# A change to a kernel

A Trainium2 kernel in raw Bass. Each change is traced through the code before it is run; then its result is given, and at the end why.

## The inputs

From the reference program:

~~~python
D_MODEL = 1024
BATCH = 1
SEQ = 512
DEPTH = 1
PLE_DIM = 256
EPS = 1e-6
GM_WIDTH = 512
GM_GROUPS = 8
GM_CHUNK = 128
HG_HEADS = 4
HG_KEY = 128
HG_VAL = 128
HG_CHUNK = 64
HG_KW = HG_HEADS * HG_KEY
HG_VW = HG_HEADS * HG_VAL
IN_SPLITS = [GM_WIDTH, GM_WIDTH, HG_KW, HG_KW, HG_VW, HG_VW, D_MODEL, D_MODEL]
IN_COLS = sum(IN_SPLITS)
N_GROUPS = 4
EXP_PER_GROUP = 8
N_EXPERTS = N_GROUPS * EXP_PER_GROUP
TOP_K = 2
D_EXPERT = 512
MOE_BLOCK = 128
CHUNK = 64
Q_BLOCK = 128
SB_HEADS = 8
SB_HEAD_DIM = 64
SB_WIDTH = SB_HEADS * SB_HEAD_DIM
GLA_HEADS = 4
GLA_KEY_WIDTH = D_MODEL // 2
GLA_VALUE_WIDTH = D_MODEL
GLA_DK = GLA_KEY_WIDTH // GLA_HEADS
GLA_DV = GLA_VALUE_WIDTH // GLA_HEADS
GLA_GATE_RANK = 16
GLA_GATE_TAU = 16.0
D_FF = 4 * D_MODEL
SPLIT_SIZES = (SB_WIDTH, SB_WIDTH, SB_WIDTH,
               GLA_KEY_WIDTH, GLA_KEY_WIDTH, GLA_VALUE_WIDTH, GLA_VALUE_WIDTH, GLA_GATE_RANK,
               D_MODEL, D_MODEL)
_drawn_inputs = setup_inputs
def setup_inputs(seed=0):
    out = dict(first_inputs(seed))
    for name, value in second_inputs(seed + 1).items():
        if name != "x":
            out[name + "_2"] = value
    return out
def setup_inputs(seed=0):
    import zlib
    import numpy as np
    out = dict(_drawn_inputs(seed))
    spreads = {}
    factors = {'gm_ln_g': 8.0,
     'gm_ln_b': 27.722,
     'hg_lb_param': 4.399,
     'g_ple': 5.382,
     'norm_mix_2': 3.531,
     'b_gate_up_2': 3.983,
     'gla_norm_2': 21.502,
     'norm_mlp_2': 10.646,
     'norm_final_2': 8.046}
    for name, (base, spread) in spreads.items():
        noise = np.random.default_rng([zlib.crc32(name.encode()), seed]).standard_normal(out[name].shape)
        drawn = base * np.exp(spread * noise) if base else spread * noise
        out[name] = __import__('jax').numpy.asarray(drawn.astype(out[name].dtype))
    for name, factor in factors.items():
        out[name] = (out[name] * factor).astype(out[name].dtype)
    return out
~~~

## The kernel

This version passes the check below. Parts that the changes do not touch are left out, as marked.

~~~python
from contextlib import ExitStack
import concourse.bass as bass
from concourse import mybir
ALU = mybir.AluOpType
ACT = mybir.ActivationFunctionType
F32 = mybir.dt.float32
F32R = mybir.dt.float32r
I32 = mybir.dt.int32
AX = mybir.AxisListType
ds = bass.ds
P = 128
EPS = 1e-6
HUGE = 3.0e38
class Gemm:
    def __init__(self, after, units, chunks, taker, ktiles=4):
        self.taker, self.after = taker, after
# ... lines 17 to 22 left out
class Chain:
    def __init__(self, eng, sem):
        self.eng, self.sem, self.n = eng, sem, 0
# ... lines 26 to 29 left out
    def settle(self):
        self.eng.wait_ge(self.sem, self.n if self.turn is None else self.turn * self.per + self.n)
# ... lines 32 to 37 left out
def two_blocks(nc, A, out):
    T, D = A["x"].shape[1:]
    NT, KT = T // P, D // P
# ... lines 41 to 51 left out
    SBH, SBD = 8, 64
# ... lines 53 to 84 left out
    for _ in range(HALVES):
# ... lines 86 to 90 left out
    with ctx:
# ... lines 92 to 96 left out
        def sem(name):
            return ctx.enter_context(nc.semaphore(name))
# ... lines 99 to 108 left out
        ident = small("ident", [P, P])
# ... lines 110 to 148 left out
        act_lo = at("act_lo", 21, [P, KT, T], F32R)
# ... lines 150 to 154 left out
        xn_at = {n: at(f"xn_{n}", page, [P, NT, D]) for n, page in xn_at.items()}
        xn_at.update({n: xn_at[2] for n in (3, 4, 5)})
        gain = at("gain", F + 48, [P, D])
        gain_4 = at("gain_4", F + 44, [P, D])
# ... lines 159 to 164 left out
        ga_fm = at("ga_fm", F + 24, [P, KT, T])
        gb_fm = at("gb_fm", F + 32, [P, KT, T])
# ... lines 167 to 183 left out
        xn_hi = at("xn_hi", 21, [P, NT, D], F32R)
        xn_lo = at("xn_lo", 41, [P, NT, D], F32R)
        xgT = at("xgT", 13, [P, KT, P])
        sel = at("sel", 15, [P, NT, P], F32R)
# ... lines 188 to 190 left out
        xg_first = at("xg_first", F + 48, [P, D])
        xg_next = at("xg_next", 35, [P, D])
        y_hi_sb = at("y_hi_sb", F + 48, [P, D], F32R)
        y_lo_sb = at("y_lo_sb", 19, [P, D], F32R)
# ... lines 195 to 199 left out
        route_f = at("route_f", 33, [P, KT, ROUTED])
        routed_T = at("routed_T", 13, [P, KT, T])
# ... lines 202 to 228 left out
        gain_2 = at("gain_2", F + 0, [P, D])
        xg_tm = at("xg_tm", F + 8, [P, NT, D])
        pg_stage = at("pg_stage", F + 4, [P, 4, 512])
        ple_tm = at("ple_tm", F + 16, [P, NT, D])
        sg_t = [at(f"sg_t{j}", F + 24 + j, [P, 512]) for j in range(4)]
        sq_tm = at("sq_tm", F + 28, [P, NT, D])
        ple_stage = at("ple_stage", 29, [P, PD // P, D])
# ... lines 236 to 238 left out
        ple_hi = at("ple_hi", 37, [P, PD // P, D], F32R)
        ple_lo = at("ple_lo", 49, [P, PD // P, D], F32R)
# ... lines 241 to 243 left out
        gv_tm = at("gv_tm", F + 12, [P, NT, D])
# ... lines 245 to 251 left out
        low_f = at("low_f", F + 20, [P, KT, P])
        low_hi = at("low_hi", F + 22, [P, KT, P], F32R)
        low_lo = at("low_lo", F + 24, [P, KT, P], F32R)
# ... lines 255 to 266 left out
        go_all = at("go", F + 20, [P, KT, T])
        go = [go_all[:, (n + KT // 2) % KT, :] for n in range(KT)]
# ... lines 269 to 271 left out
        gs_fm = at("gs_fm", F + 12, [P, KT, T])
        gg_fm = at("gg_fm", F + 4, [P, KT, T])
        mix_hi = at("mix_hi", F + 20, [P, KT, T], F32R)
        mix_lo = at("mix_lo", F + 28, [P, KT, T], F32R)
# ... lines 276 to 280 left out
        bank = [ctx.enter_context(nc.psum_tensor(f"bank{b}", [P, 512], F32)) for b in range(8)]
        gb, mb = bank[:4], bank[4:]
# ... lines 283 to 309 left out
        AT_YO = AT_MERGED + KT
        AT_YG = AT_YO + NH
        AT_MIX = AT_YG + KT
        merged = sem("merged")
        route_in, logits_done = sem("route_in"), sem("logits_done")
        r_expd = sem("r_expd")
        r_shift, r_pool = sem("r_shift"), sem("r_pool")
        picked, ranked, routed = sem("picked"), sem("ranked"), sem("routed")
        xn_hi_done, xn_lo_done = sem("xn_hi_done"), sem("xn_lo_done")
# ... lines 319 to 324 stand in the diff
        y_hi_out, y_lo_out = sem("y_hi_out"), sem("y_lo_out")
        spread_done, moe_added = sem("spread_done"), sem("moe_added")
        extra_in = sem("extra_in")
        ring_in = [sem(f"ring_in{j}") for j in range(6)]
# ... lines 329 to 364 left out
        SB_STEPS = NT * (SBH // 2)
        def sb_spare(n):
            return mb[1 if n % NT == 2 else 3][:, 3 * P:4 * P]
        def gla_bank(n):
# ... lines 369 to 382 stand in the diff
        def col(i):
            return slice(i, i + 1) if isinstance(i, int) else ds(i, 1)
        @block.sync
        def _(sp):
            def load_chunk(c, s, w, cols, kc, ktiles=4):
# ... lines 388 to 392 left out
                src = w[kc * 512:kc * 512 + ktiles * P, cols].rearrange("(k p) n -> p k n", p=P)
                sp.dma_start(w_stage[s][:, 0:ktiles, :], src).then_inc(w_loaded[s], 16)
            def load_unit(g, u, w, col):
                for kc in range(g.chunks):
                    c = g.chunk0 + u * g.chunks + kc
                    load_chunk(c, c % 2, w, slice(col, col + 512), kc, g.ktiles)
# ... lines 399 to 407 left out
            def load_gain(n, g):
                if n in (2, 4):
                    dst, done = (gain_2, gain_2_in) if n == 2 else (gain_4, gain_4_in)
                    sp.dma_start(dst[:, :], g.rearrange("(o d) -> o d", o=1).broadcast_to([P, D])).then_inc(done, 16)
                    return
                if n == 5:
                    sp.wait_ge(y_lo, AT_YG + KT)
                elif n:
                    sp.wait_ge(n_xn, NT * (2 if n == 3 else n))
                sp.dma_start(gain[:, :], g.rearrange("(o d) -> o d", o=1).broadcast_to([P, D]))\
# ... lines 418 to 422 left out
            for b, done in ((0, first_rows_in), (1, w_loaded[0])):
                rows = w_in[b * 2 * P:(b + 1) * 2 * P, 512:2 * 512]
                sp.dma_start(w_stage[0][:, 2 * b:2 * b + 2, :], rows.rearrange("(k p) n -> p k n", p=P)).then_inc(done, 16)
            for t in range(1, NT):
                sp.dma_start(x[:, t, :], x_dram[t]).then_inc(x_in[t], 16)
            load_chunk(1, 1, w_in, slice(512, 2 * 512), 1)
# ... lines 429 to 437 left out
            def piece_used(n, j, whole=False):
                if j < 8:
                    sp.wait_ge(up_done, n * 4 + (j // 2 + 1))
                elif j < 10 and not whole:
# ... lines 442 to 444 left out
            def load_piece(j, e0, dst=None, done=None):
# ... lines 446 to 448 left out
                if j < 8:
                    w = A["w1"] if j < 4 else A["w3"]
                    rows = w[0, ds(e, 1), :, :].rearrange("e (p k) n -> p (e k) n", k=KT)[:, 4 * h:4 * h + 4, :]
                else:
                    rows = A["w2"][0, ds(e, 1), :, :].rearrange("e (p k) n -> p (e k) n", k=4)[:, 2 * h:2 * h + 2, :]
                dst, done = (ring[j], ring_in[j // 2]) if dst is None else (dst, done)
                sp.dma_start(dst[:, :, :].rearrange("p k n -> p (k n)"), rows.rearrange("p k n -> p (k n)"))\
                    .then_inc(done, 16)
            sp.wait_ge(y_lo, AT_MERGED + KT)
# ... lines 458 to 490 left out
            load_chunk(g_pg.chunk0, 0, A["w_pg"][0], slice(0, 512), 0)
# ... lines 492 to 504 left out
            sp.dma_start(pg_stage[:, :, :], A["w_pg"][0, 512:D, 0:512].rearrange("(k p) n -> p k n", p=P))\
# ... lines 506 to 522 left out
            for s in range(2):
                sp.wait_ge(gates_stored[s], 16 * KT)
            sp.wait_ge(gl_o, KT)
            for gates, half, done in ((gs_fm, gates_dram[0:KT], sb_gate_in),
                                      (gg_fm, gates_dram[KT:2 * KT], gla_gate_in)):
                sp.dma_start(gates[:, :, :], half.rearrange("k p t -> p k t")).then_inc(done, 16)
# ... lines 529 to 541 left out
        def _(pool):
# ... lines 543 to 545 left out
            own.did(pool.memset(ident[:, :], 0.0))
# ... lines 547 to 551 left out
            pool.affine_select(out=ident[:, :], in_=ident[:, :], compare_op=ALU.not_equal, fill=1.0,
# ... lines 553 to 663 left out
        def _(act):
# ... lines 665 to 681 left out
            def sum_squares(n, t):
                own.did(act.activation(xn_at[n][:, t, :], x[:, t, :], ACT.Square, accum_out=ssq[:, t:t + 1]))
                own.settle()
                act.activation(rstd[:, t:t + 1], ssq[:, t:t + 1], ACT.Sqrt, bias=eps_col[:, 0:1],
                               scale=1.0 / D).then_inc(n_sd, 1)
# ... lines 687 to 708 left out
            def first_high(b, done):
                act.wait_ge(done, 16)
# ... lines 711 to 743 left out
            for u, (dst, func) in enumerate(((f_fm, ACT.Sigmoid), (q_fm, ACT.Silu),
# ... lines 745 to 751 left out
                prev = (dst, func)
# ... lines 753 to 781 left out
            for t in range(NT):
                scores_out(t)
                if t == 1:
                    evac_unit(g_ga.chunk1 - 1, lambda j: act.activation(ga_fm[:, 4 + j, :], gb[j][:, :], ACT.Sigmoid))
# ... lines 786 to 793 left out
            evac_unit(g_gb.chunk1 - 1, lambda j: act.activation(gb_fm[:, 4 + j, :], gb[j][:, :], ACT.Sigmoid))
# ... lines 795 to 818 left out
            def half_square(u, t, sums):
                half = slice(u * 512, (u + 1) * 512)
                return act.activation(squared[t % 3][:, :], x[:, t, half], ACT.Square, scale=float(D) ** -0.5,
# ... lines 822 to 834 left out
            def row_high(t):
                act.activation(xn_hi[:, t, :], xn_at[1][:, t, :], ACT.Copy).then_inc(xn_hi_done, 1)
# ... lines 837 to 847 left out
            root(2)
            routed_out(0)
            row_high(0)
            root(3)
# ... lines 852 to 859 stand in the diff
            act.wait_ge(r_shift, 2)
            act.activation(r_d[:, :], r_top[1][:, :], ACT.Exp).then_inc(r_expd, 1)
            def experts_act(r):
                def rows(n, first=False):
                    xg_by_row = by_row(xg_of(n, r))
                    for b in range(1 if first else 2):
                        act.wait_ge(rows_in, n * 2 + (b + 1))
# ... lines 867 to 873 stand in the diff
                                       ACT.Copy).then_inc(rows_out, 1)
                def embedding_high():
                    for b in range(2):
                        act.wait_ge(p_turned, b + 1)
                        act.activation(pT_hi[:, b, :], mb[b][:, :], ACT.Copy).then_inc(p_hi, 1)
                    act.activation(ple_hi[:, :, :], ple_stage[:, :, :], ACT.Copy).then_inc(p_hi, 1)
                def pair(i, first=False, last=False):
                    n = pair_number(i, r)
                    if last and r is None:
                        embedding_high()
                    act.wait_ge(up_done, n * 4 + 2)
                    if first and r is None:
# ... lines 886 to 890 left out
                    if not last:
                        rows(n + 1)
                    if first:
                        act.wait_ge(valued, 1 if r is None else r + 1)
                    for b in range(2):
                        act.wait_ge(down_done, n * 3 + (b + 2))
                        act.sem_inc(wait_carrier, 1)
                        act.activation(y_hi_sb[:, b * 512:(b + 1) * 512], gb[1 + b][:, :], ACT.Copy,
                                       scale=slot_gate[:, col(i)]).then_inc(y_hi_out, 1)
                rows(pair_number(0, r), first=True)
                pair(0, first=True)
# ... lines 902 to 906 left out
            with act.If(fullest > SLOTS):
                with act.Fori(1, ROUNDS) as r:
                    with act.If(fullest > r * SLOTS):
                        experts_act(r)
                        act.wait_ge(moe_added, r * (8 * PAIRS) + 8 * PAIRS)
                        act.sem_inc(wait_carrier, 1)
            def embedding_out(i):
                u, j = divmod(i, 4)
                act.wait_ge(ple_tiles, i + 1)
                act.activation(ple_tm[:, j, u * 512:(u + 1) * 512], gb[j][:, :], ACT.Copy).then_inc(out_act, 1)
# ... lines 917 to 935 left out
            for t in range(NT):
                act.activation(sq_tm[:, t, :], x[:, t, :], ACT.Square, scale=float(D) ** -0.5,
                               accum_out=ssq[:, t:t + 1]).then_inc(n_sd, 1)
            act.activation(table_col[:, :], one_col[:, :], ACT.Sigmoid)
            def gate_rows(u, j, before):
# ... lines 941 to 943 left out
                act.activation(sg_t[j][:, :], gb[j][:, :], ACT.Sigmoid, scale=rstd[:, j:j + 1]).then_inc(out_act, 1)
            def row_squares(rows, u, t, sums, junk):
                half = slice(u * 512, (u + 1) * 512)
                return act.activation(junk[:, t, half], rows[:, t, half], ACT.Square, scale=float(D) ** -0.5,
# ... lines 948 to 1000 left out
            unit(g_gv.chunk0, lambda j: act.activation(gv_tm[:, j, 0:512], gb[j][:, :], ACT.Copy))
            unit(g_gv.chunk0 + 2, lambda j: act.activation(gv_tm[:, j, 512:D], gb[j][:, :], ACT.Copy))
# ... lines 1003 to 1012 left out
            def key_tile(j):
                act.wait_ge(pe_tiles, 4 * (g_qk.chunk0 + 3) + j + 1)
                act.activation(sbk[:, j, :], gb[j][:, :], ACT.Copy).then_inc(out_act, 1)
            def gla_out(h, j):
                act.wait_ge(pe_tiles, h * 8 + (4 * (g_gla.chunk0 + 1) + j + 1))
                act.activation(g_all[:, 4 * h + j, :], gb[j][:, :], ACT.Copy).then_inc(out_act, 1)
# ... lines 1019 to 1058 left out
            def gate_unit(u):
                for j in range(4):
# ... lines 1061 to 1064 left out
                    act.activation(gate_out[n % 2][:, :], gb[j][:, :], ACT.Sigmoid).then_inc(out_act, 1)
# ... lines 1066 to 1099 left out
            for u in range(2):
# ... lines 1101 to 1104 left out
                for k in range(4 * u, 4 * u + 4):
                    act.wait_ge(yg_done, k + 1)
                    act.activation(act_hi[:, (k + 4) % KT, :], go[k], ACT.Copy).then_inc(y_hi, 1)
# ... lines 1108 to 1120 left out
            def relu_unit(h, u, chunk):
                for j in range(4):
# ... lines 1123 to 1126 left out
                    act.activation(relu_t[j][:, :], gb[j][:, :], ACT.Relu).then_inc(out_act, 1)
# ... lines 1128 to 1151 left out
        def _(dve):
# ... lines 1153 to 1169 left out
            def scale_rows(n, t):
# ... lines 1171 to 1176 left out
                dst = x if n == 3 else xn_at[n]
# ... lines 1178 to 1214 left out
            def first_low(b):
                half = slice(2 * b, 2 * b + 2)
# ... lines 1217 to 1326 left out
            def gate_tile(dst, k, j):
                return dve.tensor_tensor(dst[:, k, :], dst[:, k, :], gb[j][:, :], ALU.mult).then_inc(out_dve, 1)
# ... lines 1329 to 1355 left out
            def add_tile(u, j, width=512):
                xt = x[:, j, u * 512:(u + 1) * 512]
                return dve.tensor_tensor(xt, xt, gb[j][:, :], ALU.add)
# ... lines 1359 to 1364 left out
            def row_low(t):
                dve.wait_ge(xn_hi_done, t + 1)
                rest(xn_lo[:, t, :], xn_at[1][:, t, :], xn_hi[:, t, :]).then_inc(xn_lo_done, 1)
# ... lines 1368 to 1370 left out
            scale_rows(1, 0)
            scale_rows(1, 1)
            output_row(2, 7)
            scale_rows(1, 2)
# ... lines 1375 to 1381 stand in the diff
            dve.wait_ge(r_pool, 1)
            grp = logits[:, :, 0:NG]
            def per_token(v, n):
                return v.rearrange("p (t o) -> p t o", o=1).broadcast_to([P, NT, n])
# ... lines 1386 to 1402 left out
            for n in range(2):
                did(dve.tensor_reduce(r_top[n][:, :], r_sel[:, :, :], AX.X, ALU.max))
                first_of_max(r_pick[n], r_sel[:, :, :], r_top[n][:, :], NE, r_tmp[:, :, :])
                if n == 0:
                    did(dve.scalar_tensor_tensor(r_sel[:, :, :], r_pick[0], -HUGE, r_sel[:, :, :],
# ... lines 1408 to 1414 stand in the diff
            own.did(dve.tensor_tensor(r_rank[:, :, :], ranks, first_place[:, :].rearrange("p (o e) -> p o e", o=1)
                                      .broadcast_to([P, NT, NE]), ALU.add))
            own.settle()
            did(dve.tensor_scalar(r_hi[:, :, :], r_hi[:, :, :], SLOTS.bit_length() - 1, None, ALU.arith_shift_right))
# ... lines 1419 to 1423 left out
            def over_pair(dst):
                did(dve.tensor_reduce(dst[:, :, :].rearrange("p n e -> p (n e)"),
# ... lines 1426 to 1444 left out
            def make_sel(i, n):
                def place(c):
                    return place_in[:, c, col(i)]
                if not isinstance(n, int) or n:
                    dve.wait_ge(rows_in, n * 2)
                for t in range(NT):
                    dve.tensor_scalar(sel[:, t, :], iota_place[:, :], place(t), None, ALU.is_equal).then_inc(sel_made, 1)
                    dve.wait_ge(sel_made, n * 8 + 2 * t + 1)
                    dve.scalar_tensor_tensor(sel[:, t, :], iota_place[:, :], place(NT + t), sel[:, t, :].bitcast(F32),
                                             ALU.is_equal, ALU.add).then_inc(sel_made, 1)
            def add_spread(n, u, t, half, bank):
                dve.wait_ge(spread_done, n * 8 + (u + 1))
                xt = x[:, t, half * 512:(half + 1) * 512]
                dve.tensor_tensor(xt, xt, bank[:, :], ALU.add).then_inc(moe_added, 1)
            def experts_dve(r):
                if r is not None:
                    for places in (r_place[:, :], place_in[:, :, :]):
# ... lines 1462 to 1472 stand in the diff
                    dve.tensor_scalar(place_1h[:, n, :], iota_place[:, :], r_place[:, n:n + 1], None, ALU.is_equal)\
                        .then_inc(placed, 1)
                dve.scalar_tensor_tensor(pair_token[:, :, :], pair_gate[:, :, :], 0.0,
                                         token_col[:, :].rearrange("p (n o) -> p n o", n=1)
                                         .broadcast_to([P, 2 * NT, PAIRS]), ALU.not_equal, ALU.mult)\
                    .then_inc(placed, 1)
                def gate_up_product(n):
# ... lines 1480 to 1482 left out
                    dve.tensor_tensor(by_column, by_column, mb[3][:, :].rearrange("s (q k) -> s k q", k=4), ALU.mult)\
                        .then_inc(gated_done, 1)
# ... lines 1485 to 1488 left out
                def gatedT_copy(n):
                    dve.wait_ge(gated_turned, n + 1)
                    dve.tensor_copy(gatedT[:, :, :], gb[0][:, :].rearrange("p (k t) -> p k t", k=4))\
                        .then_inc(gatedT_out, 1)
                def outputs_low(i, n):
                    for b in range(2):
                        dve.wait_ge(y_hi_out, n * 2 + (b + 1))
                        half = slice(b * 512, (b + 1) * 512)
                        dve.scalar_tensor_tensor(y_lo_sb[:, half], gb[1 + b][:, :], slot_gate[:, col(i)],
                                                 y_hi_sb[:, half].bitcast(F32), ALU.mult, ALU.subtract)\
                            .then_inc(y_lo_out, 1)
                def pair(i, first=False):
                    n = pair_number(i, r)
                    make_sel(i + 1, n + 1)
                    gate_up_product(n)
                    if first:
# ... lines 1505 to 1518 stand in the diff
                    dve.wait_ge(p_hi, 3)
                    for b in range(2):
                        rest(pT_lo[:, b, :], mb[b][:, :], pT_hi[:, b, :]).then_inc(p_lo, 1)
                    rest(ple_lo[:, :, :], ple_stage[:, :, :], ple_hi[:, :, :]).then_inc(p_lo, 1)
                def last_pair():
                    i = PAIRS - 1
                    n = pair_number(i, r)
                    if r is None:
                        embedding_low()
# ... lines 1528 to 1534 stand in the diff
                    outputs_low(i, n)
                    dve.wait_ge(moe_added, n * 8)
                    for u, (t, half, bank) in enumerate(FINAL):
                        add_spread(n, u, t, half, bank)
                pair(0, first=True)
# ... lines 1540 to 1544 left out
            with dve.If(fullest > SLOTS):
                with dve.Fori(1, ROUNDS) as r:
                    with dve.If(fullest > r * SLOTS):
                        dve.wait_ge(moe_added, r * (8 * PAIRS))
                        experts_dve(r)
                        dve.wait_ge(moe_added, r * (8 * PAIRS) + 8 * PAIRS)
# ... lines 1551 to 1560 left out
            dve.wait_ge(moe_added, 8 * PAIRS)
# ... lines 1562 to 1574 left out
            def embed(u, j):
                half = slice(u * 512, (u + 1) * 512)
# ... lines 1577 to 1580 left out
            def final_gain(u, j):
                half = slice(u * 512, (u + 1) * 512)
# ... lines 1583 to 1668 left out
            for n in range(SB_STEPS):
# ... lines 1670 to 1681 left out
                elif t == 2:
# ... lines 1683 to 1685 left out
            def copy_scores(n):
                for t in range(NT):
                    dve.wait_ge(gl_mm, NT * n + t + 1)
                    mask = (level_mask[:, n, :] if n < LEVELS else ident[:, :].bitcast(I32))
# ... lines 1690 to 1695 left out
            def distances(n):
                b0, b1, mid = halves(la_sum, 1 << n)
                e0, e1, _ = halves(gl_e, 1 << n)
# ... lines 1699 to 1755 left out
            def gla_low(k):
                dve.wait_ge(y_hi, AT_YG + k + 1)
                rest(act_lo[:, (k + 4) % KT, :], go[k], act_hi[:, (k + 4) % KT, :]).then_inc(y_lo, 1)
# ... lines 1759 to 1794 left out
            def hidden_unit(h, u):
# ... lines 1796 to 1800 left out
                for j in range(4):
# ... lines 1802 to 1804 left out
                    dst = [hidden[:, ds(u * 4 + j, 1), :].rearrange("p o t -> p (o t)") for hidden in (hid_lo, hid_hi)]
                    rest(dst[0], relu_sq[j][:, :], dst[1]).then_inc(hid_lo_done, 1)
# ... lines 1807 to 1827 left out
        def _(pe):
            def tile_passes(g, chunk, tile, s, kc, j, fm, a_hi=act_hi, a_lo=act_lo, base=(0, 4, 8, 12),
# ... lines 1830 to 1838 left out
                cols = slice(j * P, (j + 1) * P)
# ... lines 1840 to 1869 left out
            def turn(dst, src, rows=P):
                return pe.transpose(dst, src, ident[0:rows, 0:rows])
# ... lines 1872 to 1880 left out
            def first_norm_and_product(g):
                def first(j):
# ... lines 1883 to 1885 left out
                first(0)
                turn_rows(0, 1)
                turn_rows(0, 2)
                first(1)
                turn_rows(0, 3)
                first(2)
                first(3)
# ... lines 1893 to 1917 left out
            def half_split(count):
                return lambda kc, j: j == 0 and pe.wait_ge(y_lo, count + 4 * (kc + 1))
# ... lines 1920 to 1922 left out
            for _ in range(12):
                pe.matmul(gb[3][:, 0:P], ident[:, :], ident[:, :], start=True, stop=True, skip_group_check=True)
# ... lines 1925 to 1936 left out
            for j in range(NH):
                pe.matmul(mb[j][:, :].rearrange("p (c t) -> p c t", t=P), group_sel[:, j * P:(j + 1) * P], every_chunk,
                          start=True, stop=False, skip_group_check=True)
            pe.wait_ge(v_normed, NT)
            for j in range(NH):
                for t in range(NT):
                    cols = slice(t * P, (t + 1) * P)
                    for q in range(2):
                        g = 2 * j + q
                        ins = pe.matmul(mb[j][q * GD:(q + 1) * GD, cols], v_tm[:, t, g * GD:(g + 1) * GD],
                                        w_spT[:, g, :], start=False, stop=True, skip_group_check=True)
# ... lines 1948 to 1951 left out
            for t in range(NT):
                cols = slice(t * P, (t + 1) * P)
                if t >= 2:
                    pe.wait_ge(hg_att_out, 3 * (t - 1))
                for h in range(NH):
                    ins = pe.matmul(mb[2 * (t % 2)][:, h * P:(h + 1) * P], f_fm[:, h, cols], q_fm[:, h, cols],
                                    start=True, stop=True, skip_group_check=True)
                ins.then_inc(hg_att, 1)
                for h in range(NH):
                    ins = pe.matmul(mb[2 * (t % 2) + 1][0:HC, h * P:(h + 1) * P], kend_fm[:, h, t * P:t * P + HC],
                                    q_fm[:, h, cols], start=True, stop=True, skip_group_check=True)
# ... lines 1963 to 1970 left out
            def tile_states():
                pe.wait_ge(kend_done, NT)
                for t in range(NT - 1):
                    for h in range(NH):
                        cols = slice(h * P, (h + 1) * P)
                        ins = pe.matmul(mb[t][:, cols], kend_tm[:, t, cols], i_tm[:, t, cols], start=True, stop=True,
                                        skip_group_check=True)
# ... lines 1978 to 1986 left out
            for h in range(NH):
                for t in range(NT):
                    cols = slice(t * P, (t + 1) * P)
                    ins = pe.matmul(mb[h][:, cols], i_tm[:, t, h * P:(h + 1) * P], attT[:, t, h, :], start=True,
                                    stop=(t == 0), skip_group_check=True)
                    if t:
                        ins = pe.matmul(mb[h][:, cols], s_hg[:, t - 1, h, :], q_fm[:, h, cols], start=False, stop=True,
                                        skip_group_check=True)
                ins.then_inc(hg_o, 1)
            pe.wait_ge(y_lo, NH)
            def head_squares(kc, j):
                if j == 1 and not squared:
                    squared.append(1)
                    pe.wait_ge(hg_sq, NH)
                    for h in range(NH):
                        ins = pe.matmul(mb[0][32 * h:32 * h + 32, :], ones[:, 0:32], sq_fm[:, h, :], start=True,
                                        stop=True, skip_group_check=True)
# ... lines 2004 to 2021 left out
            def logits_of(t):
                for k in range(KT):
                    if k % 4 == 0:
                        pe.wait_ge(n_hi, turned_before(1) + 2 * t + k // 4 + 1)
                    ins = pe.matmul(gb[1][:, t * ROUTED:(t + 1) * ROUTED], routed_T[:, k, t * P:(t + 1) * P],
                                    route_f[:, k, :], start=(k == 0), stop=(k == KT - 1), skip_group_check=True)
                return ins
            pe.wait_ge(route_in, 32)
            for t in range(1, NT):
# ... lines 2031 to 2037 stand in the diff
            for back in range(NT):
                ins = pe.matmul(mb[2][:, back * NE:NT * NE], (ones if back else earlier)[:, 0:P],
                                any_flat[:, 0:(NT - back) * NE], start=(back == 0), stop=(back == NT - 1),
                                skip_group_check=True)
# ... lines 2042 to 2045 left out
            for _ in range(7):
                pe.matmul(gb[0][:, 0:P], ident[:, :], ident[:, :], start=True, stop=True, skip_group_check=True)
            def experts_pe(r):
                def gather(n, first=False):
                    if not first:
                        pe.wait_ge(rows_out, n * 2)
                    elif r is not None:
                        pe.wait_ge(moe_added, n * 8)
                    def rows(part, t, b):
                        return pe.matmul(mb[b][:, :], sel[:, t, :], part[:, t, b * 512:(b + 1) * 512],
                                         start=(part is xn_hi and t == 0), stop=(part is xn_lo and t == NT - 1))
                    if first:
                        for t in range(NT):
                            pe.wait_ge(sel_made, n * 8 + 2 * t + 2)
                            if r is None:
# ... lines 2061 to 2073 stand in the diff
                            for part in (xn_hi, xn_lo):
# ... lines 2075 to 2084 stand in the diff
                def spread(n, t, half, bank):
                    half = slice(half * 512, (half + 1) * 512)
                    for part in (y_hi_sb, y_lo_sb):
                        ins = pe.matmul(bank[:, :], selT[:, t * P:(t + 1) * P], part[:, half],
                                        start=(part is y_hi_sb), stop=(part is y_lo_sb))
                    ins.then_inc(spread_done, 1)
# ... lines 2091 to 2093 left out
                def piece_in(n, k, ahead):
                    if k >= EXTRA // 2 or (isinstance(n, int) and n == 0):
                        pe.wait_ge(ring_in[k], n * 32 + 32)
                    elif ahead:
# ... lines 2098 to 2100 left out
                def gate_table():
                    pe.wait_ge(placed, 2 * NT + 1 if r is None else r * (2 * NT + 1) + 2 * NT + 1)
                    for c in range(2 * NT):
                        ins = pe.matmul(gb[1][:, 0:PAIRS], place_1h[:, c, :], pair_gate[:, c, :], start=(c == 0),
                                        stop=(c == 2 * NT - 1), skip_group_check=True)
                    for t in range(NT):
                        for c in (t, NT + t):
                            ins = pe.matmul(gb[1][:, (1 + t) * PAIRS:(2 + t) * PAIRS], place_1h[:, c, :],
                                            pair_token[:, c, :], start=(c == t), stop=(c == NT + t),
                                            skip_group_check=True)
                    ins.then_inc(tabled, 1)
                def up(n, first=False, ahead=False):
                    if not isinstance(n, int) or n > 1:
                        pe.wait_ge(moe_added, n * 8 - 8)
                    for w, dst in ((0, mb[2]), (1, mb[3])):
                        if not isinstance(n, int) or n:
                            pe.wait_ge(gated_done, n)
# ... lines 2118 to 2123 stand in the diff
                                    mine = slice(q * SLOTS, (q + 1) * SLOTS)
                                    from_extra = ahead and 2 * w + kh < EXTRA // 2
                                    weights = (extra if from_extra else ring)[4 * w + 2 * kh + q]
                                    ins = pe.matmul(dst[mine, :], xgT[:, 4 * kh + k, mine], weights[:, k, :],
                                                    start=(kh == 0 and k == 0), stop=(kh == 1 and k == 3),
                                                    skip_group_check=True)
                            ins.then_inc(up_done, 1)
                def turn_gated(n):
                    pe.wait_ge(gated_done, n + 1)
                    for k in range(4):
                        ins = turn(gb[0][:, k * P:(k + 1) * P], gated[:, k * P:(k + 1) * P])
                    ins.then_inc(gated_turned, 1)
                def down_matmul(n, k, nh, q):
                    mine = slice(q * SLOTS, (q + 1) * SLOTS)
                    return pe.matmul(gb[1 + nh][mine, :], gatedT[:, k, mine],
                                     ring[8 + 2 * (k // 2) + q][:, 2 * (k % 2) + nh, :], start=(k == 0),
# ... lines 2140 to 2165 stand in the diff
                            for nh in range(2):
                                for q in range(2):
                                    ins = down_matmul(n, k, nh, q)
                                if k == 3:
                                    ins.then_inc(down_done, 1)
                        if kh == 0:
# ... lines 2172 to 2178 left out
                def last_pair():
                    n = pair_number(PAIRS - 1, r)
                    pe.wait_ge(rows_out, n * 2 + 2)
                    if r is None:
                        turn_embedding()
                    up(n)
                    output_cut(n - 1)
                    if r is None:
                        pe.wait_ge(p_lo, 2)
# ... lines 2188 to 2197 stand in the diff
                    for kh in range(2):
                        piece_in(n, 4 + kh, False)
                    pe.wait_ge(moe_added, n * 8 - 6)
                    for nh in range(2):
# ... lines 2202 to 2205 left out
                    pe.wait_ge(selT_out, n * 4 + 4)
                    pe.wait_ge(moe_added, n * 8)
                    for u, (t, half, bank) in enumerate(FINAL):
                        if u % NT == 0:
# ... lines 2210 to 2216 stand in the diff
                with pe.Fori(2 if r is None else 1, PAIRS - 1) as i:
                    pair(i)
                last_pair()
            counts = []
            experts_pe(None)
            fullest = counts[0]
            with pe.If(fullest > SLOTS):
                with pe.Fori(1, ROUNDS) as r:
                    with pe.If(fullest > r * SLOTS):
                        experts_pe(r)
                        pe.wait_ge(moe_added, r * (8 * PAIRS) + 8 * PAIRS)
                        pe.sem_inc(wait_carrier, 1)
            def embedding_tile(i):
# ... lines 2230 to 2232 left out
                else:
                    pe.wait_ge(moe_added, 8 * (PAIRS - 1) + bank_added[j])
                cols, half = slice(j * P, (j + 1) * P), slice(u * 512, (u + 1) * 512)
                for k in range(PD // P):
                    for n, (left, right) in enumerate(((pT_hi, ple_hi), (pT_hi, ple_lo), (pT_lo, ple_hi))):
                        ins = pe.matmul(gb[j][:, :], left[:, k, cols], right[:, k, half], start=(k == 0 and n == 0),
# ... lines 2239 to 2266 left out
            for k in range(KT):
                for n, (left, right) in enumerate(((low_hi, act_hi), (low_hi, act_lo), (low_lo, act_hi))):
                    ins = pe.matmul(mb[0][:, :], left[:, k, :], right[:, k, :], start=(k == 0 and n == 0),
                                    stop=(k == KT - 1 and n == 2))
# ... lines 2271 to 2276 left out
            def scores(n):
# ... lines 2278 to 2286 left out
                for q in range(2):
                    rows = slice(q * SBD, (q + 1) * SBD)
                    pe.matmul(mb[q][:, 0:(t + 1) * P], sbq[rows, h, t * P:(t + 1) * P], sbk[rows, h, 0:(t + 1) * P],
# ... lines 2290 to 2297 left out
            def outputs(n):
# ... lines 2299 to 2304 left out
                for b in range(t + 1):
                    for q in range(2):
                        head = h * P + q * SBD
                        ins = pe.matmul(sb_spare(n)[q * SBD:(q + 1) * SBD, :], sbv[:, b, head:head + SBD],
                                        sb_wT[q][:, b, :], start=(b == 0), stop=(b == t), skip_group_check=True)
# ... lines 2310 to 2328 left out
            def gates_tiles(first, count):
                for i in range(first, first + count):
# ... lines 2331 to 2334 left out
            for n in range(LEVELS + 1):
                if n < LEVELS:
                    pe.wait_ge(gl_prod, 2 * n + 2)
                for t in range(NT):
                    cols = slice(t * P, (t + 1) * P)
                    if n:
                        pe.wait_ge(gl_copied, NT * (n - 1) + t + 1)
                    for h in range(NH):
                        left, right = (gl_qk, gl_qk) if n < LEVELS else (gk_fm, gq_fm)
                        ins = pe.matmul(mb[t][:, h * P:(h + 1) * P], left[:, h, cols], right[:, h, cols],
                                        start=True, stop=True, skip_group_check=True)
# ... lines 2346 to 2353 left out
            for t in range(NT - 1):
# ... lines 2355 to 2357 left out
                for h in range(NH):
                    ins = pe.matmul(mb[2 * (t % 2) + h // 2][:, (h % 2) * DV:(h % 2 + 1) * DV],
                                    gkend_tm[:, t, h * P:(h + 1) * P], gv_tm[:, t, h * DV:(h + 1) * DV],
                                    start=True, stop=True, skip_group_check=True)
# ... lines 2362 to 2364 left out
            def squares(h):
                pe.wait_ge(gl_sq, 2 * h + 2)
                for v in range(2):
                    ins = pe.matmul(mb[2][32 * h:32 * h + 32, :], ones[:, 0:32], gsq[h % 2][:, v, :],
                                    start=(v == 0), stop=(v == 1), skip_group_check=True)
                ins.then_inc(gl_ss, 1)
            for n in range(KT):
# ... lines 2372 to 2374 left out
                for t in range(NT):
                    cols = slice(t * P, (t + 1) * P)
                    vals = slice((n % 2) * P, (n % 2 + 1) * P)
                    ins = pe.matmul(gla_bank(n)[:, cols], gv_tm[:, t, n * P:(n + 1) * P], g_att[:, t, h, :], start=True,
                                    stop=(t == 0), skip_group_check=True)
                    if t:
                        ins = pe.matmul(gla_bank(n)[:, cols], s_gla[t - 1][:, h, vals], gq_fm[:, h, cols], start=False,
                                        stop=True, skip_group_check=True)
# ... lines 2383 to 2423 left out
~~~

## The check

Each version is built for the chip and then run in the instruction-level simulator with its race detector on. The run must end, and the outputs must be finite and agree with the reference within bounds. A version can fail by a data race, a semaphore race, a deadlock, NaN or inf, wrong values, a read of memory that it has not written, or a refusal by the build. The simulator fills memory that was never written with NaN and refuses most reads of bytes that still belong to an earlier tile.

## Change 1, to the kernel above

~~~diff
--- before.py
+++ after.py
@@ -319,6 +319,7 @@
         placed, tabled, valued, next_round = sem("placed"), sem("tabled"), sem("valued"), sem("next_round")
         sel_made, selT_out = sem("sel_made"), sem("selT_out")
         rows_in, xg_out, rows_turned, rows_out = sem("rows_in"), sem("xg_out"), sem("rows_turned"), sem("rows_out")
+        xg_second = sem("xg_second")
         up_done, down_done = sem("up_done"), sem("down_done")
         silu_done, gated_done = sem("silu_done"), sem("gated_done")
         gated_turned, gatedT_out = sem("gated_turned"), sem("gatedT_out")
@@ -369,14 +370,16 @@
             return mb[(0, 1, 3)[n % 3]]
         def pair_number(i, r):
             return i if r is None else i + r * PAIRS
-        def spread_bank(u):
-            return (gb[1], gb[2], gb[3], mb[2], mb[3], gb[0], gb[3], mb[2])[u]
+        def spread_bank(u, r):
+            if r is None:
+                return (gb[1], gb[2], gb[3], mb[0], mb[1], mb[2], mb[3], gb[3])[u]
+            return (gb[1], gb[2], gb[3], mb[2], mb[3])[u if u < 5 else u - 3]
         def xg_of(n, r):
             return xg_first if r is not None or isinstance(n, int) and n < 2 else xg_next
         def by_row(xg):
             return xg[:, :].rearrange("s (k q) -> s q k", k=KT)
         def last_bank(u):
-            return (gb[1], gb[2], mb[0], mb[1], mb[2], mb[3], mb[0], mb[1])[u]
+            return (gb[1], gb[2], mb[0], mb[1], mb[2], mb[3], mb[0], gb[3])[u]
         FINAL = ((0, 0, gb[0]), (1, 0, gb[3]), (2, 0, gb[1]), (3, 0, mb[0]),
                  (0, 1, gb[2]), (1, 1, mb[1]), (2, 1, mb[2]), (3, 1, mb[3]))
         bank_added = [next(k + 1 for k, (_, _, b) in enumerate(FINAL) if b is gb[j]) for j in range(4)]
@@ -852,8 +855,8 @@
             routed_out(1)
             row_high(1)
             routed_out(2)
+            row_high(2)
             routed_out(3)
-            row_high(2)
             row_high(3)
             act.wait_ge(r_shift, 1)
             act.activation(r_exp[:, :, :], r_grp[:, :, :], ACT.Exp).then_inc(r_expd, 1)
@@ -867,7 +870,8 @@
                         if r is not None and not first and b == 0:
                             act.wait_ge(spread_done, n * 8 - 8)
                         act.activation(xg_by_row[:, b * (P // 2):(b + 1) * (P // 2), :],
-                                       mb[b][:, :].rearrange("s (q k) -> s q k", k=KT), ACT.Copy).then_inc(xg_out, 1)
+                                       mb[b][:, :].rearrange("s (q k) -> s q k", k=KT), ACT.Copy)\
+                            .then_inc(xg_out, 2 if first else 1)
                     for b in range(2):
                         act.wait_ge(rows_turned, n * 2 + (b + 1))
                         act.activation(xgT[:, 4 * b:4 * b + 4, :], mb[b][:, :].rearrange("p (k t) -> p k t", k=4),
@@ -1375,7 +1379,8 @@
             output_row(3, 8)
             row_low(0)
             scale_rows(1, 3)
-            row_low(1)
+            for t in range(1, NT):
+                row_low(t)
             dve.wait_ge(logits_done, 1)
             own.did(dve.tensor_copy(logits[:, :, :], gb[1][:, 0:NT * ROUTED].rearrange("p (t e) -> p t e", t=NT)))
             own.settle()
@@ -1408,7 +1413,6 @@
                                                  ALU.mult, ALU.add))
             dve.tensor_tensor(r_any[:, :, :], r_pick[0], r_pick[1], ALU.add).then_inc(picked, 1)
             dve.tensor_tensor(r_top[1][:, :], r_top[1][:, :], r_top[0][:, :], ALU.subtract).then_inc(r_shift, 1)
-            row_low(2)
             dve.wait_ge(ranked, 1)
             ranks = mb[2][:, 0:NT * NE].rearrange("p (t e) -> p t e", t=NT)
             own.did(dve.tensor_copy(r_hi[:, :, :], ranks))
@@ -1462,11 +1466,9 @@
                         dve.tensor_scalar(places, places, -float(FAR), None, ALU.add).then_inc(next_round, 1)
                     dve.wait_ge(next_round, r * 2)
                 make_sel(0, pair_number(0, r))
-                if r is None:
-                    row_low(3)
                 dve.wait_ge(rows_in, 2 * pair_number(0, r) + 2)
                 dve.tensor_copy(by_row(xg_first)[:, P // 2:P, :], mb[1][:, :].rearrange("s (q k) -> s q k", k=KT))\
-                    .then_inc(xg_out, 1)
+                    .then_inc(xg_second, 1)
                 if r is None:
                     gate_columns()
                 for n in range(2 * NT):
@@ -1505,14 +1507,16 @@
                         dve.wait_ge(tabled, 1 if r is None else r + 1)
                         dve.tensor_copy(slot_tables[:, :, :], gb[1][:, 0:(1 + NT) * PAIRS]
                                         .rearrange("p (v i) -> p v i", i=PAIRS)).then_inc(valued, 1)
-                    gatedT_copy(n)
                     if first:
+                        gatedT_copy(n)
                         dve.wait_ge(valued, 1 if r is None else r + 1)
                     else:
                         if not isinstance(n, int) or n > 1:
                             dve.wait_ge(moe_added, n * 8 - 8)
                         for u in range(2 * NT):
-                            add_spread(n - 1, u, u // 2, u % 2, spread_bank(u))
+                            if u == 5:
+                                gatedT_copy(n)
+                            add_spread(n - 1, u, u // 2, u % 2, spread_bank(u, r))
                     make_selT(i)
                     outputs_low(i, n)
                 def embedding_low():
@@ -1528,7 +1532,7 @@
                     gate_up_product(n)
                     dve.wait_ge(moe_added, n * 8 - 8)
                     for u in range(2 * NT):
-                        if u == 5:
+                        if u == 3:
                             gatedT_copy(n)
                         add_spread(n - 1, u, u // 2, u % 2, last_bank(u))
                     make_selT(i)
@@ -2031,7 +2035,7 @@
                 turn_rows(1, t)
                 logits_of(t - 1)
             logits_of(NT - 1).then_inc(logits_done, 1)
-            for _ in range(20):
+            for _ in range(26):
                 pe.matmul(gb[0][:, 0:P], ident[:, :], ident[:, :], start=True, stop=True, skip_group_check=True)
             pe.wait_ge(picked, 1)
             any_flat = r_any[:, :, :].rearrange("p t e -> p (t e)")
@@ -2061,13 +2065,12 @@
                                 pe.wait_ge(xn_hi_done, t + 1)
                             for b in range(2):
                                 rows(xn_hi, t, b)
-                        for t in range(NT):
-                            if r is None:
-                                pe.wait_ge(xn_lo_done, t + 1)
-                            for b in range(2):
+                        if r is None:
+                            pe.wait_ge(xn_lo_done, NT)
+                        for b in range(2):
+                            for t in range(NT):
                                 ins = rows(xn_lo, t, b)
-                                if t == NT - 1:
-                                    ins.then_inc(rows_in, 1)
+                            ins.then_inc(rows_in, 1)
                     else:
                         pe.wait_ge(sel_made, n * 8 + 8)
                         for b in range(2):
@@ -2075,10 +2078,18 @@
                                 for t in range(NT):
                                     ins = rows(part, t, b)
                             ins.then_inc(rows_in, 1)
-                def turn_gathered(n):
+                def turn_gathered(n, first=False):
                     xg = xg_of(n, r)
-                    pe.wait_ge(xg_out, n * 2 + 2)
                     for b in range(2):
+                        if not first:
+                            pe.wait_ge(xg_out, n * 2 + (b + 1))
+                        elif b == 0:
+                            pe.wait_ge(xg_out, n * 2 + 2)
+                        else:
+                            for _ in range(2):
+                                pe.matmul(gb[0][:, 0:P], ident[:, :], ident[:, :], start=True, stop=True,
+                                          skip_group_check=True)
+                            pe.wait_ge(xg_second, 1 if r is None else r + 1)
                         for k in range(4):
                             ins = turn(mb[b][:, k * P:(k + 1) * P], xg[:, (4 * b + k) * P:(4 * b + k + 1) * P])
                         ins.then_inc(rows_turned, 1)
@@ -2118,6 +2129,8 @@
                         if first and r is None and w:
                             pe.wait_ge(routed, 1)
                         for kh in range(2):
+                            if w == 0:
+                                pe.wait_ge(rows_out, n * 2 + (kh + 1))
                             piece_in(n, 2 * w + kh, ahead)
                             for k in range(4):
                                 for q in range(2):
@@ -2140,26 +2153,27 @@
                                      stop=(k == 3), skip_group_check=True)
                 def pair(i, first=False, ahead=False):
                     n = pair_number(i, r)
-                    pe.wait_ge(rows_out, n * 2 + 2)
                     up(n, first, ahead)
                     if first:
                         gate_table()
                     gather(n + 1)
-                    turn_gated(n)
                     if not first:
                         output_cut(n - 1)
                         for u in range(2 * NT):
-                            if u == 5:
-                                pe.wait_ge(gatedT_out, n + 1)
-                            elif u >= 6:
-                                pe.wait_ge(moe_added, n * 8 + (u - 11))
-                            spread(n - 1, u // 2, u % 2, spread_bank(u))
+                            if r is None and u in (3, 4):
+                                pe.wait_ge(xg_out, n * 2 + u)
+                            elif u == (5 if r is None else 3):
+                                pe.wait_ge(gated_done, n + 1)
+                            elif u == 7 or r is not None and u > 4:
+                                pe.wait_ge(moe_added, n * 8 + ((3 if r is None else u - 2) - 8))
+                            spread(n - 1, u // 2, u % 2, spread_bank(u, r))
+                    turn_gated(n)
+                    if not first:
+                        pe.wait_ge(moe_added, n * 8 - 3)
                     turn_gathered(n + 1)
                     if first:
                         pe.wait_ge(valued, 1 if r is None else r + 1)
                     pe.wait_ge(gatedT_out, n + 1)
-                    if not first:
-                        pe.wait_ge(moe_added, n * 8 - 6)
                     for kh in range(2):
                         piece_in(n, 4 + kh, ahead)
                         for k in (2 * kh, 2 * kh + 1):
@@ -2188,10 +2202,11 @@
                     for u in range(2 * NT):
                         if u == 4:
                             pe.wait_ge(gated_done, n + 1)
-                        elif u >= 6:
-                            pe.wait_ge(moe_added, n * 8 + (u - 11))
+                        elif u == 5:
+                            turn_gated(n)
+                        elif u == 6:
+                            pe.wait_ge(moe_added, n * 8 - 5)
                         spread(n - 1, u // 2, u % 2, last_bank(u))
-                    turn_gated(n)
                     if r is None:
                         counts.append(pe.value_load(most[0:1, 0:1], min_val=0, max_val=T))
                     pe.wait_ge(gatedT_out, n + 1)
@@ -2210,7 +2225,7 @@
                             pe.wait_ge(y_lo_out, n * 2 + half + 1)
                         spread(n, t, half, bank)
                 gather(pair_number(0, r), first=True)
-                turn_gathered(pair_number(0, r))
+                turn_gathered(pair_number(0, r), first=True)
                 pair(0, first=True)
                 if r is None:
                     pair(1, ahead=True)
~~~

### Trace

1. The diff, hunk by hunk.
 - New semaphore `xg_second`.
 - `spread_bank(u, r)`: first round uses gb1, gb2, gb3, mb0, mb1, mb2, mb3, gb3; later rounds gb1, gb2, gb3, mb2, mb3, gb3, mb2, mb3. `last_bank(7)` becomes gb3.
 - Act: `row_high(2)` moves ahead of `routed_out(3)`.
 - Act: the `xg_out` copy increments by 2 when `first`.
 - Vector: `row_low(1..3)` all run before the `logits_done` wait; the two later calls go.
 - Vector: its first-pair copy of mb1 into `xg_first` now increments `xg_second`.
 - Vector pair: `gatedT_copy` at u == 5; in the last pair at u == 3.
 - PE: 26 filler matmuls instead of 20.
 - PE first gather: the low part runs b outer, t inner, with one `xn_lo_done` wait.
 - PE `turn_gathered`: waits split per b, with two fillers into gb0.
 - PE `up`: `rows_out` wait per kh. PE `pair`: spreads precede `turn_gated`, with new waits.
 - PE last pair: `turn_gated` at u == 5. The first `turn_gathered` call gets `first=True`.

2. `xn_lo` and `xn_hi` order. Can `row_low(3)` ahead of `logits_done` deadlock? It waits `xn_hi_done >= 4`, from `row_high(3)`. That Act line follows `routed_out(3)` and precedes `act.wait_ge(r_shift, 1)`. Row 3 is scaled by `scale_rows(1, 3)`, earlier on the vector queue, so there is no cycle. What held the pages of `xn_lo` rows 2 and 3 before is in lines left out.

3. First gather. For `xn_lo`, b = 0 runs t 0..3 into mb0 and increments `rows_in`; b = 1 then runs into mb1. Act reads mb0 at `n*2+1` while PE writes mb1, a different bank. The start matmul is `xn_hi`, t == 0, per bank, and the stop is at `xn_lo`, t == 3. The sums are unchanged.

4. Count of `xg_out`. A first pair adds 2 from Act's one copy, and a later pair adds 1 + 1, so pair n starts at 2n. The thresholds `n*2 + 2` and `n*2 + (b + 1)` agree. Act is now the only incrementer among the printed lines. The Trainium skill's overview says compute semaphores increment by 1; whether the builder refuses 2 is not stated, so the verdict does not rest on it.

5. Banks in pair n, first round. u = 3 goes into mb0 after `xg_out >= 2n+3`, which is Act's copy of the gathered mb0 for pair n+1; u = 4 goes into mb1 after 2n+4. u = 5 and 6 go into mb2 and mb3 after `gated_done >= n+1`. u = 7 goes into gb3 after `moe_added >= 8n-5`, i.e. 8(n-1)+3, the add of u = 2. Before `turn_gathered` overwrites mb0 and mb1 comes `moe_added >= 8n-3`, the add of u = 4. That also covers gb1 and gb2 for the down matmuls, so the removed `n*8 - 6` is subsumed.

6. Does the vector queue block on `gatedT_copy` at u == 5? It has done adds 0..4. PE's spreads need at most add 2 in the first round. In later rounds u = 5, 6, 7 need 8n-5, 8n-4, 8n-3, i.e. adds 2, 3, 4. PE thus reaches `turn_gated` and the copy proceeds.

7. Last pair. The vector queue copies `gatedT` at u == 3, after adds 0..2. PE at u == 4 waits `gated_done`, at u == 5 turns, and at u == 6 needs 8n-5, which is add 2 (mb0). gb3 at u == 7 was last added by 8n-8, waited for in `up`. `FINAL` starts after `moe_added >= 8n`. No cycle, no bank overlap.

8. `up` with split waits. Half kh reads `xgT[:, 4 * kh + k, mine]`; Act writes `xgT[:, 4 * b:4 * b + 4, :]`, one `rows_out` each. With kh = b the halves match, and w == 1 runs after both waits. This split is sound.

9. `turn_gathered`. Which columns of `xg` does each half-copy write, and which does each turn read? The view is `xg[:, :].rearrange("s (k q) -> s q k", k=KT)`. With D = 1024 and KT = 8, q has 128 values and column = 128k + q. The copy for b takes `xg_by_row[:, b * (P // 2):(b + 1) * (P // 2), :]`: b = 0 writes q 0..63 for every k, and b = 1 writes q 64..127 for every k. So b = 0 fills columns 0–63, 128–191, ..., 896–959, and b = 1 fills 64–127, 192–255, ..., 960–1023.

10. The turns read `xg[:, (4 * b + k) * P:(4 * b + k + 1) * P]`. For b = 0, k = 0 that is columns 0–127, of which 64–127 come from the second copy. Every turn of b = 0 needs both copies. The split is by q for the writers and by k for the reader, unlike step 8.

11. First call, n = 0. PE waits only `xg_out >= 2`, given at once by Act's copy of mb0. Columns 64–127 are written by the vector copy `by_row(xg_first)[:, P // 2:P, :]`, which increments `xg_second`. PE waits for `xg_second` only in the b == 1 branch, after the four turns of b == 0. Does another wait order them? The vector copy starts after `rows_in >= 2`, an increment from PE itself; nothing returns from the vector engine to PE before those turns. `xg_out` formerly included the vector increment, and that edge has gone. Act and vector are independent engines, and semaphores are their only order. So PE's read of columns 64–127, 192–255, 320–383 and 448–511 is unordered with the vector write.

12. Other trips. In `pair(0)` no spreads run, and `turn_gathered(1)` for b == 0 waits `xg_out >= 3`, Act's first copy only; Act's second copy is unordered with the read of columns 64–127 of `xg_first`. In first-round pairs n >= 1 the u == 4 wait `xg_out >= 2n+4` already covers both copies. Later rounds skip that wait, so the gap reopens.

13. Weighing. Banks, counts and the deadlock candidates close. The unordered read in step 11 occurs on the first `turn_gathered` of every run and depends on no runtime condition. Stale values could follow from it (`xg_first` shares F + 48 with `gain`), but the race detector meets the conflicting access itself: PE transposing `xg_first` while the vector copy into the same columns is not ordered with it. The forecast is a data race on `xg_first`.

Verdict before the run: it fails with a data race (chance of passing: 4 in 100).

### Result

The version failed with a data race.

~~~text
RaceCondition: Single-core race (core 0)
WRITE(xg_first_140) without proper synchronization with prior op READ(xg_first_140) which is PE instruction #1650, but this WRITE is only synchronized with PE instructions through #1649.
Prior Instruction I-6591 :  PE Matmult wait:S[xg_out]>=2 out=[dt.float32@bank4_set:[[512, 128], [1, 128]]] in=[dt.float32@ident_50_set:[[128, 128], [1, 128]], dt.float32@xg_first_140_set:[[1024, 128], [1, 128]]] start_tensor_calc=True stop_tensor_calc=True is_transpose=True tile_size=(128, 128) tile_position=(0, 0) 
Current Instruction I-3346 : DVE TensorCopy wait:S[rows_in]>=2 out=[dt.float32@xg_first_140_set+64:[[1024, 128], [1, 64], [128, 8]]] in=[dt.float32@bank5_set:[[512, 128], [1, 512]]]  update:S[xg_second]++1
~~~

## Why change 1 failed

Another version passed the same check. Against the failing version (the hunks that bear on the fault; 2 others are left out):

~~~diff
--- before.py
+++ after.py
@@ -865,13 +865,14 @@
             def experts_act(r):
                 def rows(n, first=False):
                     xg_by_row = by_row(xg_of(n, r))
-                    for b in range(1 if first else 2):
+                    for b in range(2):
                         act.wait_ge(rows_in, n * 2 + (b + 1))
                         if r is not None and not first and b == 0:
                             act.wait_ge(spread_done, n * 8 - 8)
-                        act.activation(xg_by_row[:, b * (P // 2):(b + 1) * (P // 2), :],
-                                       mb[b][:, :].rearrange("s (q k) -> s q k", k=KT), ACT.Copy)\
-                            .then_inc(xg_out, 2 if first else 1)
+                        count = P // 4 if first and b else P // 2
+                        act.activation(xg_by_row[:, b * (P // 2):b * (P // 2) + count, :],
+                                       mb[b][:, 0:count * KT].rearrange("s (q k) -> s q k", k=KT), ACT.Copy)\
+                            .then_inc(xg_out, 1)
                     for b in range(2):
                         act.wait_ge(rows_turned, n * 2 + (b + 1))
                         act.activation(xgT[:, 4 * b:4 * b + 4, :], mb[b][:, :].rearrange("p (k t) -> p k t", k=4),
@@ -1466,9 +1467,9 @@
                         dve.tensor_scalar(places, places, -float(FAR), None, ALU.add).then_inc(next_round, 1)
                     dve.wait_ge(next_round, r * 2)
                 make_sel(0, pair_number(0, r))
-                dve.wait_ge(rows_in, 2 * pair_number(0, r) + 2)
-                dve.tensor_copy(by_row(xg_first)[:, P // 2:P, :], mb[1][:, :].rearrange("s (q k) -> s q k", k=KT))\
-                    .then_inc(xg_second, 1)
+                dve.wait_ge(rows_right, 1 if r is None else r + 1)
+                dve.tensor_copy(by_row(xg_first)[:, 3 * P // 4:P, :],
+                                gb[2][:, 0:256].rearrange("s (q k) -> s q k", k=KT)).then_inc(xg_right, 1)
                 if r is None:
                     gate_columns()
                 for n in range(2 * NT):
@@ -2080,16 +2086,13 @@
                             ins.then_inc(rows_in, 1)
                 def turn_gathered(n, first=False):
                     xg = xg_of(n, r)
+                    if first:
+                        for _ in range(3):
+                            pe.matmul(gb[0][:, 0:P], ident[:, :], ident[:, :], start=True, stop=True,
+                                      skip_group_check=True)
+                        pe.wait_ge(xg_right, 1 if r is None else r + 1)
+                    pe.wait_ge(xg_out, n * 2 + 2)
                     for b in range(2):
-                        if not first:
-                            pe.wait_ge(xg_out, n * 2 + (b + 1))
-                        elif b == 0:
-                            pe.wait_ge(xg_out, n * 2 + 2)
-                        else:
-                            for _ in range(2):
-                                pe.matmul(gb[0][:, 0:P], ident[:, :], ident[:, :], start=True, stop=True,
-                                          skip_group_check=True)
-                            pe.wait_ge(xg_second, 1 if r is None else r + 1)
                         for k in range(4):
                             ins = turn(mb[b][:, k * P:(k + 1) * P], xg[:, (4 * b + k) * P:(4 * b + k + 1) * P])
                         ins.then_inc(rows_turned, 1)
~~~

The halves are cut on different axes. `xg[:, :].rearrange("s (k q) -> s q k", k=KT)` puts element (q, k) at column 128k + q, so the vector copy into `[:, P // 2:P, :]` fills columns 64–127, 192–255 and so on. The first PE turn reads columns 0–127, hence needs both copies. Change 1 made that turn wait only `xg_out >= 2`, which Act's single copy meets by adding 2, and put `pe.wait_ge(xg_second, ...)` in the b == 1 branch, after four turns.

The message names exactly this pair: the transpose with `wait:S[xg_out]>=2`, reading 128 columns of `xg_first`, and the DVE write at `+64`, ordered with PE only through #1649. That is likely the last gather matmul, which feeds `rows_in`.

The repair waits `xg_right` and `xg_out, n * 2 + 2` before the b loop, so every turn follows all copies; Act again adds 1 per copy, and the vector engine copies q 96–127 only. This cures the ordering, not just the report.

The deciding rule is in the code's column arithmetic, plus the Trainium skill's architecture overview: engines run in parallel and synchronize only through semaphores. A chip would be exposed too: the transpose can take stale columns (not run).

The trace in hindsight. The forecast was right. Step 11 decided it, on the column sets of steps 9 and 10; the message shows the same wait, the same 128-column read and the write at +64. 

Step 4's open doubt, an increment of 2 on a compute semaphore, is settled for the build: the program was built and reached the simulator. Step 2 left the earlier use of the `xn_lo` pages to left-out lines; the passing version keeps that early `row_low` order.

Step 12's second gap, `turn_gathered(1)` after `xg_out >= 3`, was not reached by this run. The passing version lacks it, because `pe.wait_ge(xg_out, n * 2 + 2)` again precedes both halves: 4 for n = 1.

To carry over. When one wait for a whole buffer is split into waits per half, work out the columns each writer fills and each reader takes through its own rearrange; a half by q is not a half by k.
